# A change to a kernel

A Trainium2 kernel in raw Bass. Each change is traced through the code before it is run; then its result is given, and at the end why.

## The inputs

From the reference program:

~~~python
D_MODEL = 2048
BATCH = 1
SEQ = 512
DEPTH = 1
DEC_BATCH = 8
DEC_SEQ = 1
PAST_LEN = 1024
PAGE_SIZE = 128
HEAD_DIM = 64
N_HEADS = (D_MODEL // 2) // HEAD_DIM
N_KV = N_HEADS // 4
Q_PER_KV = N_HEADS // N_KV
ATTN_W = N_HEADS * HEAD_DIM
KV_W = 2 * N_KV * HEAD_DIM
CMP_BLOCK = 32
CMP_STRIDE = 16
CMP_R = CMP_BLOCK // CMP_STRIDE
CMP_HIDDEN = 2 * HEAD_DIM
SEL_BLOCK = 64
SEL_TOPN = 16
WINDOW = 512
SEL_Q_BLOCK = 64
WIN_Q_BLOCK = 128
SELECT_FORCE = 1.0e4
ATTN_SCALE = HEAD_DIM ** -0.5
D_INNER = D_MODEL // 2
SSM_HEAD_DIM = 64
N_SSM_HEADS = D_INNER // SSM_HEAD_DIM
N_SSM_GROUPS = 2
SSM_HEADS_PER_GROUP = N_SSM_HEADS // N_SSM_GROUPS
D_STATE = 128
CONV_W = 4
CONV_DIM = D_INNER + 2 * N_SSM_GROUPS * D_STATE
SSD_CHUNK = 256
MIX_W = ATTN_W + D_INNER
D_FF = 4 * D_MODEL
IN_SPLITS = (ATTN_W, KV_W, KV_W, KV_W, 3 * N_HEADS, D_INNER, CONV_DIM, N_SSM_HEADS)
IN_COLS = sum(IN_SPLITS)
NORM_EPS = 1e-5
kernel_name = 'nsa_ssd_parallel_hybrid_step'
~~~

The reference program's inputs, by name, type and shape:

~~~text
x_prompt: float32 [1, 512, 2048]
x_sample: float32 [8, 1, 2048]
cache_kv_cmp: float32 [1, 80, 128, 2, 4, 64]
cache_kv_sel: float32 [1, 80, 128, 2, 4, 64]
state_kv_win: float32 [1, 8, 512, 2, 4, 64]
state_conv: float32 [1, 8, 3, 1536]
state_ssm: float32 [1, 8, 16, 64, 128]
page_table: int32 [8, 8]
ln_mix: float32 [1, 2048]
w_in: float32 [1, 2048, 5184]
cmp_pe: float32 [1, 2, 32, 64]
cmp_w1: float32 [1, 2, 32, 64, 128]
cmp_b1: float32 [1, 2, 128]
cmp_w2: float32 [1, 2, 128, 64]
cmp_b2: float32 [1, 2, 64]
conv_w: float32 [1, 4, 1536]
conv_b: float32 [1, 1536]
dt_bias: float32 [1, 16]
a_log: float32 [1, 16]
d_skip: float32 [1, 16]
ssm_norm: float32 [1, 1024]
w_out: float32 [1, 2048, 2048]
ln_mlp: float32 [1, 2048]
w_up: float32 [1, 2048, 8192]
w_down: float32 [1, 8192, 2048]
ln_final: float32 [2048]
~~~

## The kernel

This version passes the check below. Parts that the changes do not touch are left out, as marked.

~~~python
from contextlib import ExitStack
import concourse.bass as bass
from concourse import mybir
F32 = mybir.dt.float32
F32R = mybir.dt.float32r
I32 = mybir.dt.int32
U32 = mybir.dt.uint32
ALU = mybir.AluOpType
ACT = mybir.ActivationFunctionType
AX = mybir.AxisListType
P = 128
D_MODEL = 2048
SEQ = 512
NB = 8
NT = SEQ + NB
HN = NT // 2
KT = D_MODEL // P
# ... lines 18 to 21 left out
HD = 64
NH = 16
NKV = 4
RPG = NH // NKV
KVW = 2 * NKV * HD
# ... lines 27 to 31 left out
DI = 1024
NG = 2
DS = 128
CONV_DIM = DI + 2 * NG * DS
MIX = 2048
# ... lines 37 to 41 left out
T_Q, T_KC, T_KS, T_KW, T_Z, T_X, T_GD = 0, 8, 12, 16, 20, 28, 40
NTILE = 41
DT0 = 64
PK, PN = 4, 256
# ... lines 46 to 48 left out
IN_PIECES = IN_BLOCKS * (KT // PK)
GD_PIECES = KT // PK
OUT_BLOCKS = D_MODEL // PN
OUT_PIECES = OUT_BLOCKS * (MIX // P // PK)
# ... lines 53 to 57 left out
OUT0 = IN_PIECES + GD_PIECES
MLP0 = OUT0 + OUT_PIECES
R_LNMIX, R_LNMLP, R_LNFIN, R_SSMN, R_CB, R_CW, R_B1, R_B2K = 0, 16, 32, 48, 56, 68, 116, 118
class Chain:
    def __init__(self, eng, sem):
        self.eng, self.sem, self.n = eng, sem, 0
    def step(self, ins):
        self.n += 1
        ins.then_inc(self.sem, 1)
        return ins
    def settle(self):
        self.eng.wait_ge(self.sem, self.n)
class Part:
    def __init__(self, sem, base):
        self.sem, self.base = sem, base
    def __call__(self, n):
        return self.sem, n + self.base
def build_program(nc, i, o):
    with ExitStack() as ctx:
        def sem(name):
            return ctx.enter_context(nc.semaphore(name))
# ... lines 79 to 96 left out
        d_ct, d_T, d_xT, d_bT, d_cb, d_st = series("d_pe_done", ("d_ct", 1), ("d_T", 2), ("d_xT", 8), ("d_bT", 2), ("d_cb", 2), ("d_st", 8))
        f_so, f_sq, f_rms = series("f_act_done", ("f_so", 2), ("f_sq", 8), ("f_rms", 2))
        f_T, f_sum = series("f_pe_done", ("f_T", 2), ("f_sum", 8))
        f_g, f_mix = series("f_dve_done", ("f_g", 8), ("f_mix", 8))
# ... lines 101 to 103 left out
        def at(name, shape, off, dt=F32):
            n = 4
            for s in shape[1:]:
                n *= s
            assert off + n <= limit, (name, off + n, limit)
            return nc.alloc_sbuf_tensor_at(name, shape, dt, offset=base + off)
        TILE = NT * 4
        M_CONST, M_RING = 0, 12288
        M_RAW, M_HI, M_LO = M_RING, M_RING + 16384, M_RING + 24576
        M0 = M_RING + 32768
        A0, A1, A2, A3, A4 = (M0 + n * KT * TILE for n in range(5))
        MF = A2 + NTILE * TILE
        ident = at("ident", [P, P], 0)
        ones = at("ones", [P, P], 512)
        pcol = at("pcol", [P, P], 1024)
# ... lines 119 to 141 left out
        PS = ctx.enter_context(nc.psum_tensor("PS", [P, 8, 512], F32))
        psf = PS[:].rearrange("p b n -> p (b n)")
# ... lines 144 to 147 left out
        cmpmask = at("cmpmask", [P, 4, 32], 9984)
# ... lines 149 to 154 left out
        valid0 = at("valid0", [P, 1], 11296)
        eps_col = at("eps_col", [P, 1], 11328)
# ... lines 157 to 179 left out
        for half in range(2):
# ... lines 181 to 186 left out
        for half in range(2):
# ... lines 188 to 346 left out
        def compress_act(e):
# ... lines 348 to 350 left out
            for t in range(N_ST):
# ... lines 352 to 358 left out
                for c in range(2):
# ... lines 360 to 362 left out
                    e.activation(hid_s[:, c, :, 0:NCMP_S], hid[:, c, :, 0:NCMP_S], ACT.Silu,
                                 bias=bias1[:, c:c + 1]).then_inc(c_silu, 1)
        def compress_dve(e):
            def outputs(t):
                e.wait_ge(c_w2, 2 * t + 1)
                for gp in range(2):
                    last = e.tensor_scalar(kc_T[:, gp, 2 * t:2 * t + 2, 0:NCMP_S],
                                           PS[:, 4, gp * P:gp * P + P].rearrange("p (b n) -> p b n", b=2)[:, :, 0:NCMP_S],
                                           pcol[:, R_B2K:R_B2K + 1], None, ALU.add)
                last.then_inc(c_kout, 1)
                e.wait_ge(c_w2, 2 * t + 2)
                e.tensor_tensor(vc[0:NCMP_S, 2 * t:2 * t + 2, :].rearrange("p b (g d) -> p (b g) d", d=HD),
                                PS[0:NCMP_S, 6, :].rearrange("p (x d) -> p x d", d=HD),
                                b2v_bc[0:NCMP_S, :].unsqueeze(1).to_broadcast([NCMP_S, 8, HD]),
                                ALU.add).then_inc(c_vout, 1)
# ... lines 378 to 410 left out
        def x_act(e, ch):
# ... lines 412 to 421 left out
            for k in range(KT):
                e.wait_ge(*x_turned(k + 1))
                s = 2 * (k % 3)
                e.activation(h_hi[:, k, :], psf[:, s * 512:s * 512 + NT], ACT.Copy,
                             scale=pcol[:, R_LNMIX + k:R_LNMIX + k + 1]).then_inc(x_hi.sem, 1)
# ... lines 427 to 476 left out
        def hi_piece(e, n, n0, uses, first=False, paired=False):
            e.wait_ge(w_land[n0 % N_RAW], 32 * uses)
            if not first:
                e.wait_ge(w_used, n - N_SPLIT + 1)
            for a, (hi, _, raw) in enumerate(split_views(n0, paired)):
                ins = e.activation(hi, raw, ACT.Copy)
            ins.then_inc(w_hi_rdy, 1)
        def lo_piece(e, n, n0, paired=False):
            e.wait_ge(w_hi_rdy, n + 1)
            for hi, lo, raw in split_views(n0, paired):
                ins = e.tensor_tensor(lo, raw, hi.bitcast(F32), ALU.subtract)
            ins.then_inc(w_lo_rdy, 1)
        def mul_piece(e, n, n0, bank, hi, lo, k0, first, last, tiles=2):
# ... lines 490 to 542 left out
        def proj_out(e, tile, bank):
            e.tensor_tensor(proj[:, tile], PS[:, bank:bank + 2, 0:HN], rstd_bc[:], ALU.mult).then_inc(g_out, 1)
# ... lines 545 to 561 left out
        def proj_pe(e):
            e.wait_ge(*x_lo(KT))
            e.wait_ge(*x_rms(1))
            def block(n, n0, bank):
                for kp in range(4):
                    mul_piece(e, n + kp, n0 + kp, bank, h_hi, h_lo, kp * PK, kp == 0, kp == 3)
            block(0, 0, 0)
            block(4, 4, 4)
            with e.Fori(1, IN_BLOCKS // 2) as it:
                for half in range(2):
                    e.wait_ge(g_out, it * 4 + (2 * half - 2))
                    block(it * 8 + 4 * half, 4 * half, 4 * half)
            e.wait_ge(g_out, 2 * IN_BLOCKS - 2)
            for kp in range(GD_PIECES):
                n = IN_PIECES + kp
                mul_piece(e, n, n, 0, h_hi, h_lo, kp * PK, kp == 0, kp == 3, tiles=1)
# ... lines 578 to 588 stand in the diff
            R_FILLS.append((kvs_tok[:, c * KVW:(c + 1) * KVW], NB,
                            [pt[:, T_KC + 4 * c + x, SEQ:NT] for x in range(4)]))
        for c in range(3):
            R_FILLS.append((xl_tok[:, c * 512:(c + 1) * 512], 3 + NB,
                            [pt[:, T_X + 4 * c + x, SEQ - 3:NT] for x in range(4)]))
        def rows_pe(e):
            e.wait_ge(g_out, NTILE)
            for f, (_, n, srcs) in enumerate(R_FILLS):
                if f >= 8:
                    e.wait_ge((r_act, r_dve)[f % 2], f // 2 - 3)
                for x, src in enumerate(srcs):
                    last = e.transpose(PS[0:n, f % 8, x * P:x * P + P], src, ident[:])
                last.then_inc(r_turned, 1)
        def rows_copy(e, par, copy, done):
            for f, (dst, n, _) in enumerate(R_FILLS):
                if f % 2 == par:
                    e.wait_ge(r_turned, f + 1)
                    copy(dst, PS[0:n, f % 8, :]).then_inc(done, 1)
        def rows_act(e):
            rows_copy(e, 0, lambda a, b: e.activation(a, b, ACT.Copy), r_act)
        def rows_dve(e):
            rows_copy(e, 1, lambda a, b: e.tensor_copy(a, b), r_dve)
            e.wait_ge(g_out, NTILE)
# ... lines 612 to 622 stand in the diff
            e.dma_start(o["kv_win_s"][0, :, WIN - 1].rearrange("b c g d -> b (c g d)"),
                        kvs_tok[:, 2 * KVW:3 * KVW]).then_inc(rows_out, 16)
# ... lines 625 to 631 stand in the diff
        segp_T = at("segp_T", [P, 8, 8, 32], A2 + T_KC * TILE)
        second_p = at("second_p", [P, 2, NKV, 32], A1 + 30720)
        hid_p = at("hid_p", [P, 2, NKV, 32], A1 + 31744)
# ... lines 635 to 644 stand in the diff
            e.wait_ge(*p_order(1))
            for cg in range(8):
                if cg >= 4:
                    e.wait_ge(*p_ev(cg - 3))
                for j in range(8):
                    last = e.transpose(PS[:, cg % 4, j * 32:j * 32 + 32],
                                       segp_ord[:, cg, 2 * j:2 * j + 2, :].rearrange("p j d -> p (j d)"),
                                       ident[0:32, 0:32])
# ... lines 653 to 671 left out
        def cmp_p_act(e):
            for c in range(2):
                e.wait_ge(*p_prod(c + 1))
                e.activation(second_p[:, c].rearrange("p g n -> p (g n)"), PS[:, 5 + 2 * c, 0:P],
                             ACT.Copy).then_inc(p_half.sem, 1)
            for c in range(2):
                e.wait_ge(*p_sum(c + 1))
                e.activation(hidp_s[:, c, :, 0:NCMP_P], hid_p[:, c, :, 0:NCMP_P], ACT.Silu,
# ... lines 680 to 685 stand in the diff
                e.tensor_copy(segp_T[:, cg], PS[:, cg % 4, 0:256].rearrange("p (j s) -> p j s", j=8)).then_inc(p_ev.sem, 1)
            for c in range(2):
                e.wait_ge(*p_prod(3 + c))
                e.wait_ge(*p_half(1 + c))
                e.tensor_tensor(hid_p[:, c, :, 0:NCMP_P],
                                PS[:, 4 + 2 * c, 0:P].rearrange("p (g n) -> p g n", n=32)[:, :, 0:NCMP_P],
                                second_p[:, c, :, 1:32], ALU.add).then_inc(p_sum.sem, 1)
            e.wait_ge(*p_w2(1))
            for gp in range(2):
                e.tensor_scalar(kcp_T[:, gp, 0:NCMP_P], PS[:, 0, gp * 32:gp * 32 + NCMP_P],
                                pcol[:, R_B2K:R_B2K + 1], None, ALU.add).then_inc(p_out.sem, 1)
            e.wait_ge(*p_w2(2))
            e.tensor_tensor(vcp[0:NCMP_P, :].rearrange("p (g d) -> p g d", d=HD),
                            PS[0:NCMP_P, 1, 0:256].rearrange("p (g d) -> p g d", d=HD),
                            b2v_bc[0:NCMP_P, :].unsqueeze(1).to_broadcast([NCMP_P, NKV, HD]),
                            ALU.add).then_inc(p_out.sem, 1)
        mixf = at("mixf", [P, KT, NT], A0)
        att = at("att", [P, 4, NH * HD], M_RING)
        gates = at("gates", [P, 4, 48], M_RING + 16384)
        gates_s = at("gates_s", [NB, 48], M_RING + 16384 + 768)
        AB = M_RING + 17408
        cm_r = at("cm_r", [P, P], AB, F32R)
        id_r = at("id_r", [P, P], AB + 512, F32R)
# ... lines 709 to 722 stand in the diff
        as_s, as_max, as_exp, as_T, as_Tsel, as_Twin, as_pv, as_out = (
            sem(n) for n in ("as_s", "as_max", "as_exp", "as_T", "as_Tsel", "as_Twin", "as_pv", "as_out"))
        def q_of(head, qt):
            g, r = head // 4, head % 4
            a = g % 2
            return pt[a * HD:a * HD + HD, T_Q + (g // 2) * 4 + r, qt * P:qt * P + P]
        def k_of(tile0, g, keys):
            a = g % 2
            return pt[a * HD:a * HD + HD, tile0 + g // 2, keys]
        def gate_pe(e):
            e.wait_ge(r_act, len(R_FILLS) // 2)
            e.wait_ge(r_dve, len(R_FILLS) // 2)
            e.wait_ge(*p_out(3))
            for qt in range(4):
                e.transpose(PS[:, 0, qt * 48:qt * 48 + 48], pt[0:48, T_GD, qt * P:qt * P + P], ident[0:48, 0:48])
            e.transpose(PS[0:NB, 0, 192:240], pt[0:48, T_GD, SEQ:NT], ident[0:48, 0:48]).then_inc(a_gT, 1)
        def gate_act(e):
            e.wait_ge(a_gT, 1)
            e.activation(gates[:], PS[:, 0, 0:192].rearrange("p (t n) -> p t n", n=48), ACT.Sigmoid).then_inc(a_gate.sem, 1)
            e.activation(gates_s[:], PS[0:NB, 0, 192:240], ACT.Sigmoid).then_inc(a_gate.sem, 1)
            e.activation(cm_r[:], cmask[:], ACT.Copy).then_inc(a_mask.sem, 1)
            e.activation(id_r[:], ident[:], ACT.Copy).then_inc(a_mask.sem, 1)
# ... lines 745 to 762 stand in the diff
                    e.wait_ge(ac_done, g)
                for x in range(16):
                    last = e.matmul(PS[:, 5 + x // 8, (x % 8) * HD:(x % 8) * HD + HD], pcT[0:NCMP_P, x, :],
                                    vcp[0:NCMP_P, g * HD:g * HD + HD], start=True, stop=True)
# ... lines 767 to 809 stand in the diff
            e.wait_ge(*a_mask(2))
            e.wait_ge(ac_done, NKV)
            def scores(u):
                h, qt = divmod(u, 4)
                if u >= 2:
                    e.wait_ge(as_exp, 2 * (u - 1))
                w = (qt + 1) * P
                for b, (kt, _) in enumerate(BR):
                    bank = 2 * (u % 2) + b
                    e.matmul(PS[:, bank, 0:w], q_of(h, qt), k_of(kt, h // 4, slice(0, w)), start=True, stop=False)
                    last = e.matmul(PS[:, bank, qt * P:w], id_r[:], cm_r[:], start=False, stop=True)
                last.then_inc(as_s, 1)
            def turn(u):
                qt = u % 4
# ... lines 824 to 831 left out
            def values(u):
                h, qt = divmod(u, 4)
# ... lines 834 to 852 left out
        def att_act(e):
            for u in range(NU):
                qt = u % 4
# ... lines 856 to 862 left out
                for b in range(2):
                    e.activation(prob[:, u % 2, b, 0:w], PS[:, 2 * (u % 2) + b, 0:w], ACT.Exp,
                                 bias=negmax[:, h % 2, 2 * qt + b:2 * qt + b + 1],
                                 accum_out=den[:, h % 2, 2 * qt + b:2 * qt + b + 1]).then_inc(as_exp, 1)
# ... lines 867 to 869 left out
        def window_turned(e, u):
# ... lines 871 to 874 left out
            e.activation(probT[:, u % 2, 1, 0:w], PS[:, 5, 0:w], ACT.Copy).then_inc(as_Twin, 1)
        def att_dve(e, ch):
            gv = gates[:].rearrange("p t (h b) -> p h t b", b=3)
            def row_max(u):
                h, qt = divmod(u, 4)
# ... lines 880 to 885 left out
            def head_out(h):
# ... lines 887 to 897 left out
                dst = att[:, :, h * HD:h * HD + HD]
                for b in range(2):
                    src = o_sc[:, h % 2].rearrange("p (t b) d -> p t b d", b=2)[:, :, b, :]
                    add = e.tensor_tensor(dst, dst, src, ALU.add)
# ... lines 902 to 933 left out
        NS = 4
# ... lines 935 to 970 left out
        def smp_sp(e):
# ... lines 972 to 975 left out
            for x in range(2 * NB):
                s, half = x % NS, x // NB
# ... lines 978 to 1003 left out
        def smp_pe(e):
# ... lines 1005 to 1042 left out
            def scores(b):
                e.wait_ge(n_ev_a, 3 * (b + 1))
                e.wait_ge(n_ev_d, 3 * (b + 1))
                s = b % 2
                for gp in range(2):
                    st, sp = b + gp == 0, b + gp == NB
                    for h in range(2):
                        e.matmul(PS[:, h, :], qz[:, gp, b, :], kT_s[:, s, gp, h * 512:h * 512 + 512], start=st, stop=sp)
                    last = e.matmul(PS[:, 4, :], qz[:, gp, b, :], kT_w[:, s, gp, :], start=st, stop=sp)
                last.then_inc(n_sc, 1)
# ... lines 1053 to 1084 left out
        def smp_copy(e, par, copy, done, between):
            for b in range(NB):
                if b >= 2:
                    e.wait_ge(n_sc, b - 1)
                for x in range(par, 6, 2):
                    f = 6 * b + x
                    e.wait_ge(n_fill, f + 1)
                    dst = (kT_s[:, b % 2, x // 2, (x % 2) * 512:(x % 2) * 512 + 512] if x < 4
# ... lines 1093 to 1108 left out
        def smp_dve(e, ch):
            e.wait_ge(n_free, 1)
            e.wait_ge(q_scaled, 1)
            for gp in range(2):
                for a in range(2):
                    rows_ = slice(a * HD, a * HD + HD)
                    dst = qz[rows_, gp].rearrange("p b n -> p (b n)")
# ... lines 1116 to 1153 left out
            e.tensor_reduce(smax[:, 2:3], PS[:, 4, :], AX.X, ALU.max, negate=True).then_inc(n_max.sem, 1)
# ... lines 1155 to 1162 left out
            e.tensor_reduce(smax[:, 1:2], pr_s[:, 0:1025], AX.X, ALU.max, negate=True).then_inc(n_max.sem, 1)
# ... lines 1164 to 1171 left out
            e.tensor_scalar(diag_n[:], ident[:], pr_s[:, 1024:1025], None, ALU.mult).then_inc(n_pd.sem, 1)
# ... lines 1173 to 1179 left out
            for half in range(2):
                for a in range(2):
                    src = (o_s[:] if a == half else PS[:, 1, 0:P])[half * HD:half * HD + HD, :]
                    for gp in range(2):
                        c0 = 8 * gp + 4 * a + half
                        e.tensor_copy(
                            mixf[half * HD:half * HD + HD, 4 * gp + 2 * a:4 * gp + 2 * a + 2, SEQ:NT],
                            src.rearrange("p (b h) -> p h b", h=NH)[:, c0:c0 + 3:2, :]).then_inc(n_mix.sem, 1)
        NC = SEQ // P
# ... lines 1189 to 1221 left out
        so = at("so", [P, 8, DS], A1 + 12288)
        ssm_rms = at("ssm_rms", [P, 2, NT], A2 + (T_X + 8) * TILE)
        d_cld, d_selv, d_dt = (
            sem(n) for n in ("d_cld", "d_selv", "d_dt"))
        d_xdte, d_stc = (
            sem(n) for n in ("d_xdte", "d_stc"))
        h_bc, h_min, h_ebc, h_dec, h_m, h_ce, h_y, h_out = (
            sem(n) for n in ("h_bc", "h_min", "h_ebc", "h_dec", "h_m", "h_ce", "h_y", "h_out"))
        e_diag, e_bc, e_bcs, e_new, e_rd, e_y = (
            sem(n) for n in ("e_diag", "e_bc", "e_bcs", "e_new", "e_rd", "e_y"))
# ... lines 1232 to 1238 stand in the diff
                e.dma_start(st_s[:, b % 2], i["state_ssm"][0, b].rearrange("(k h) p n -> (h p) k n", h=2))\
# ... lines 1240 to 1245 stand in the diff
            for x in range(2):
                e.wait_ge(e_st[x], 16 * NB // 2)
            e.wait_ge(f_out, 16)
        def store_state(e, b):
            e.wait_ge(e_new, b + 1)
            e.dma_start(o["ssm_s"][0, b].rearrange("(k h) p n -> (h p) k n", h=2), st_s[:, b % 2]).then_inc(e_st[b % 2], 16)
        def ssd_pool(e, ch):
# ... lines 1253 to 1256 left out
            e.affine_select(out=sel_h[R], in_=sel_h[R], compare_op=ALU.is_equal, fill=0.0, base=0,
                            pattern=[[-1, NH], [0, P]], channel_multiplier=1).then_inc(d_selv, 1)
# ... lines 1259 to 1262 left out
            for h in range(NH):
                e.wait_ge(h_ebc, h + 1)
                if h >= HS:
                    e.wait_ge(h_y, h + 1 - HS)
                e.tensor_tensor(ce[:, h % HS], ebc[:, h % HS], xa[:, 10 + h // 8, 0:SEQ], ALU.mult).then_inc(h_ce, 1)
# ... lines 1268 to 1277 left out
        def dt_dve(e, ch):
# ... lines 1279 to 1283 left out
            e.tensor_scalar(u, ex, 1.0, None, ALU.add).then_inc(d_e.sem, 1)
# ... lines 1285 to 1305 left out
            for c in range(NC):
                e.tensor_tensor_scan(acs[R, c * P:c * P + P], sp[1][R, 0:P], a[:, c * P:c * P + P], 0.0,
                                     ALU.mult, ALU.add).then_inc(d_acs.sem, 1)
            e.wait_ge(*d_acs(NC))
# ... lines 1310 to 1328 left out
        def ssd_dve(e, ch):
# ... lines 1330 to 1336 left out
            for f in range(2 * NC):
                c, half = f // 2, f % 2
# ... lines 1339 to 1349 left out
            for c in range(NC):
# ... lines 1351 to 1359 left out
                for g in range(NG):
                    e.wait_ge(*d_st(2 * c + g + 1))
                    dst = st[:, c, g * 512:g * 512 + 512]
# ... lines 1363 to 1397 left out
        def ssd_prep_act(e, b):
# ... lines 1399 to 1407 left out
            if b:
                for k in CONV_AT[b]:
                    e.wait_ge(*d_conv(k + 1))
                    e.activation(xa[:, k, :], c_tmp[:, k % 2, :], ACT.Silu,
                                 bias=pcol[:, R_CB + k:R_CB + k + 1]).then_inc(d_xa.sem, 1)
# ... lines 1413 to 1431 left out
        def ssd_pe(e):
# ... lines 1433 to 1442 left out
            for f in range(2 * NC):
                c, half = f // 2, f % 2
# ... lines 1445 to 1464 left out
            for c in range(NC):
                e.wait_ge(d_xdte, c + 1)
                for g in range(NG):
                    if c:
                        e.wait_ge(d_stc, 2 * c)
                    e.matmul(PS[:, 2 + g, :], b_tok[:, c, g * DS:g * DS + DS], xdte[:, g * 512:g * 512 + 512],
                             start=True, stop=True).then_inc(d_st.sem, 1)
# ... lines 1472 to 1474 left out
            def spread(h):
                if h >= HS:
                    e.wait_ge(h_ebc, h + 1 - HS)
                e.matmul(PS[:, SPREAD_BANK[h % HS], :], sel_h[R, h, :], acs[R, :], start=True, stop=True).then_inc(h_bc, 1)
# ... lines 1479 to 1484 left out
            for h in range(NH):
# ... lines 1486 to 1491 left out
                if h == 0:
                    e.wait_ge(d_stc, 2 * NC)
# ... lines 1494 to 1502 left out
                last.then_inc(h_y, 1)
# ... lines 1504 to 1509 left out
        def step_act(e, b):
# ... lines 1511 to 1513 left out
            e.activation(bcs[:, b % 2].rearrange("p x n -> p (x n)"), PS[:, 2 + b % 2, :],
                         ACT.Copy).then_inc(e_bcs, 1)
# ... lines 1516 to 1521 left out
        def step_diag(e, b):
            if b:
                e.wait_ge(e_bc, b + 1)
            e.tensor_tensor(diag_b[:], ident[:].unsqueeze(1).to_broadcast([P, 4, P]),
                            xa[:, 8:12, SEQ + b:SEQ + b + 1].to_broadcast([P, 4, P]), ALU.mult).then_inc(e_diag, 1)
        def step_state(e, ch, b):
# ... lines 1528 to 1535 left out
            e.tensor_tensor(s, s, tmp_s[:], ALU.add).then_inc(e_new, 1)
# ... lines 1537 to 1540 left out
            e.tensor_reduce(ys[:, :, b], tmp_s[:], AX.X, ALU.add).then_inc(e_y, 1)
        def step_last(e, ch):
            e.wait_ge(e_y, NB)
            for k in range(8):
                ch.step(e.scalar_tensor_tensor(out=mixf[:, 8 + k, SEQ:NT], in0=xa[:, k, SEQ:NT],
                                               scalar=dskip[:, k:k + 1], in1=ys[:, k, :], op0=ALU.mult, op1=ALU.add))
            ch.settle()
        def ssd_end_pe(e):
            e.wait_ge(d_stc, 2 * NC)
            e.wait_ge(h_ebc, NH)
            for k in range(8):
                last = e.transpose(PS[:, k // 4, (k % 4) * P:(k % 4) * P + P], st[:, NC - 1, k * P:k * P + P], ident[:])
# ... lines 1553 to 1565 stand in the diff
                e.wait_ge(*f_T(x + 1))
                e.activation(so[:, 4 * x:4 * x + 4, :].rearrange("p k n -> p (k n)"), PS[:, x, :],
                             ACT.Copy).then_inc(f_so.sem, 1)
            for k in range(8):
                e.wait_ge(*f_g(k + 1))
# ... lines 1571 to 1594 stand in the diff
        mix_lo = at("mix_lo", [P, KT, NT], A2, F32R)
        h2_hi = at("h2_hi", [P, KT, NT], A4, F32R)
        h2_lo = at("h2_lo", [P, KT, NT], A0, F32R)
        ssq_a = at("ssq_a", [P, NT], 4096)
        sq2 = at("sq2", [P, 2, NT], 4096 + TILE)
        u_hi = at("u_hi", [P, FC // P, NT], A1, F32R)
        u_lo = at("u_lo", [P, FC // P, NT], A1 + FC // P * TILE, F32R)
        relu = at("relu", [P, 2, 2, HN], A2)
        sqr = at("sqr", [P, 2, NT], A2 + 2 * TILE)
        y_0 = at("y_0", [P, KT, NT], A4)
        y_out = at("y_out", [P, 4, D_MODEL], A0)
        ys_out = at("ys_out", [NB, D_MODEL], A2 + 16384)
        xr_ld = sem("xr_ld")
        r_pe, r_acc, m_hi, m_lo, o_hi, o_lo, o_sq, o_sum, o_pe, o_rms, o_rstd = (
            sem(n) for n in ("r_pe", "r_acc", "m_hi", "m_lo", "o_hi", "o_lo", "o_sq", "o_sum", "o_pe", "o_rms",
                             "o_rstd"))
        G_OUT0 = NTILE
# ... lines 1612 to 1626 stand in the diff
                    n = OUT0 + 4 * blk + kp
# ... lines 1628 to 1649 stand in the diff
            for h in range(2):
# ... lines 1651 to 1672 stand in the diff
                e.activation(h2_hi[:, k, :], xf[:, k, :], ACT.Copy,
                             scale=pcol[:, R_LNMLP + k:R_LNMLP + k + 1]).then_inc(o_hi, 1)
                if k >= 2:
# ... lines 1676 to 1686 stand in the diff
                    for m in range(2):
                        residual(e, 2 * blk + m, 4 * (blk % 2) + 2 * m)
                    for k in (2 * blk, 2 * blk + 1):
                        e.wait_ge(o_hi, k + 1)
                        e.scalar_tensor_tensor(out=h2_lo[:, k, :], in0=xf[:, k, :],
                                               scalar=pcol[:, R_LNMLP + k:R_LNMLP + k + 1],
                                               in1=h2_hi[:, k, :].bitcast(F32), op0=ALU.mult,
                                               op1=ALU.subtract).then_inc(o_lo, 1)
            e.wait_ge(o_rms, 1)
            e.reciprocal(rstd_bc[:], rstd_bc[:]).then_inc(o_rstd, 1)
        def residual(e, tile, bank):
            e.tensor_tensor(x_acc[:, tile], PS[:, bank:bank + 2, 0:HN], x_acc[:, tile], ALU.add).then_inc(g_out, 1)
        def out_pool(e):
            for k in range(KT):
# ... lines 1701 to 1703 left out
                else:
                    e.wait_ge(o_sum, k)
                    e.tensor_tensor(ssq_a[:], ssq_a[:], sq2[:, k % 2, :], ALU.add).then_inc(o_sum, 1)
# ... lines 1707 to 1730 left out
        def mlp_pe(e):
            e.wait_ge(o_lo, KT)
            e.wait_ge(o_rms, 1)
            with e.Fori(0, N_CHUNK) as c:
                n0, g0 = c * CHUNK_PIECES + MLP0, c * G_CHUNK + G_MLP0
                with e.Fori(0, UP_BLOCKS // 2) as it:
                    for half in range(2):
                        e.wait_ge(g_out, g0 + it * 4 + (2 * half - 2))
# ... lines 1739 to 1741 left out
                with e.Fori(0, DOWN_BLOCKS // 2) as it:
                    for half in range(2):
                        e.wait_ge(g_out, g0 + it * 4 + (2 * half - 2 + FC // P))
                        for kp in range(2):
                            z = 2 * half + kp
                            e.wait_ge(g_out, g0 + 4 * (kp + 1))
# ... lines 1748 to 1819 left out
        def final_act(e, blk):
            for k in (2 * blk, 2 * blk + 1):
                e.wait_ge(g_out, G_LAST + k + 1)
                e.wait_ge(o_sum, KT + k - 1)
                e.activation(sq2[:, k % 2, :], xf[:, k, :], ACT.Square).then_inc(o_sq, 1)
                e.activation(y_0[:, k, :], xf[:, k, :], ACT.Copy,
                             scale=pcol[:, R_LNFIN + k:R_LNFIN + k + 1]).then_inc(y_0rdy, 1)
        def final_pool(e):
            e.wait_ge(o_pe, 1)
            for k in range(KT):
                e.wait_ge(o_sq, KT + k + 1)
                if k == 0:
                    e.tensor_copy(ssq_a[:], sq2[:, 0, :]).then_inc(o_sum, 1)
                else:
                    e.wait_ge(o_sum, KT + k)
                    e.tensor_tensor(ssq_a[:], ssq_a[:], sq2[:, k % 2, :], ALU.add).then_inc(o_sum, 1)
# ... lines 1836 to 1839 left out
        def final_pe(e):
            e.wait_ge(g_out, G_LAST + KT)
            e.wait_ge(o_sum, 2 * KT)
# ... lines 1843 to 1846 left out
            e.wait_ge(y_0rdy, KT)
# ... lines 1848 to 1854 left out
        def final_out(e, par, copy, done):
            for f, (t, q) in enumerate(Y_FILLS):
                if f % 2 == par:
                    n = P if t < 4 else NB
                    dst = y_out[:, t, q * 512:q * 512 + 512] if t < 4 else ys_out[:, q * 512:q * 512 + 512]
                    e.wait_ge(y_T, f + 1)
                    copy(dst, PS[0:n, f % 6, :], y_rstd[0:n, t:t + 1]).then_inc(done, 1)
        def final_act2(e):
            e.wait_ge(y_rs, 1)
            e.activation(y_rms[:, 0:4], PS[:, 7, 0:4], ACT.Sqrt, scale=1.0 / D_MODEL, bias=eps_col[:]).then_inc(y_col, 1)
            e.activation(y_rms[0:NB, 4:5], PS[0:NB, 7, 4:5], ACT.Sqrt, scale=1.0 / D_MODEL,
                         bias=eps_col[0:NB, :]).then_inc(y_col, 1)
# ... lines 1867 to 1869 left out
        def final_dve(e):
            e.wait_ge(y_col, 2)
            e.reciprocal(y_rstd[:, 0:4], y_rms[:, 0:4]).then_inc(y_ready, 1)
            e.reciprocal(y_rstd[0:NB, 4:5], y_rms[0:NB, 4:5]).then_inc(y_ready, 1)
# ... lines 1874 to 1884 left out
        @block.sync
        def _(e):
            const_sp(e)
            x_sp(e)
            proj_sp(e)
            rows_sp(e)
# ... lines 1891 to 1897 stand in the diff
            final_sp(e)
            e.wait_ge(win_out, 16 * NB)
        @block.gpsimd
        def _(e):
            ch = Chain(e, pool_ch)
            const_pool(e, ch)
# ... lines 1904 to 1987 left out
~~~

## The check

Each version is built for the chip and then run in the instruction-level simulator with its race detector on. The run must end, and the outputs must be finite and agree with the reference within bounds. A version can fail by a data race, a semaphore race, a deadlock, NaN or inf, wrong values, a read of memory that it has not written, or a refusal by the build. The simulator fills memory that was never written with NaN and refuses most reads of bytes that still belong to an earlier tile. The race detector takes semaphore waits and drains, with what follows from them, as order. Queue order serves between TensorE's matmuls and transposes, except in the row-tile case below; on another engine it does not order a compute instruction's write after an earlier compute instruction's read, whatever the distance. It also counts as data races, when nothing orders them, two engines on one PSUM bank and 32-partition quadrant, reads included; two matmuls from different row tiles of one tiling mode into one bank and quadrant; and two Pool instructions in which different Q7 cores both read or both write the same 16 partitions, the cores being counted from each operand's start partition. A wait on an engine's compute instruction covers its earlier compute instructions. Most reads of SBUF or PSUM bytes last written under another tensor's name are refused, padding included.

## Change 1, to the kernel above

~~~diff
--- before.py
+++ after.py
@@ -578,11 +578,12 @@
         kv_tok = at("kv_tok", [P, 4, 3 * KVW], A1)
         kvs_tok = at("kvs_tok", [NB, 3 * KVW], A1 + 24576)
         xl_tok = at("xl_tok", [3 + NB, CONV_DIM], M_HI)
+        cmp_rows_out = sem("cmp_rows_out")
         r_turned, r_act, r_dve, q_scaled, rows_out = (
             sem(n) for n in ("r_turned", "r_act", "r_dve", "q_scaled", "rows_out"))
         R_FILLS = []
-        for t in range(4):
-            for c in range(3):
+        for c in range(3):
+            for t in range(4):
                 R_FILLS.append((kv_tok[:, t, c * KVW:(c + 1) * KVW], P,
                                 [pt[:, T_KC + 4 * c + x, t * P:t * P + P] for x in range(4)]))
         for c in range(3):
@@ -612,11 +613,14 @@
             e.tensor_scalar(pt[:, T_Q:T_Q + 8, :], pt[:, T_Q:T_Q + 8, :], HD ** -0.5, None,
                             ALU.mult).then_inc(q_scaled, 1)
         def rows_sp(e):
-            e.wait_ge(r_act, len(R_FILLS) // 2)
-            e.wait_ge(r_dve, len(R_FILLS) // 2)
             for c, name in enumerate(("kv_cmp_p", "kv_sel_p", "kv_win_p")):
+                if c < 2:
+                    e.wait_ge(r_act, (2, len(R_FILLS) // 2)[c])
+                    e.wait_ge(r_dve, (2, len(R_FILLS) // 2)[c])
                 e.dma_start(o[name].rearrange("a b (t p) c g d -> p (a b t) (c g d)", p=P),
-                            kv_tok[:, :, c * KVW:(c + 1) * KVW]).then_inc(rows_out, 16)
+                            kv_tok[:, :, c * KVW:(c + 1) * KVW]).then_inc(rows_out if c else cmp_rows_out, 16)
+                if c == 0:
+                    cmp_p_load(e)
             for c, name in enumerate(("kv_cmp_s", "kv_sel_s")):
                 e.dma_start(o[name].rearrange("a b t c g d -> (a b t) (c g d)"),
                             kvs_tok[:, c * KVW:(c + 1) * KVW]).then_inc(rows_out, 16)
@@ -625,7 +629,7 @@
             e.dma_start(o["conv_p"][0, 0], xl_tok[0:3, :]).then_inc(rows_out, 16)
             e.dma_start(o["conv_s"][0, :, 2], xl_tok[3:3 + NB, :]).then_inc(rows_out, 16)
             e.dma_start(o["conv_s"][0, :, 0:2], i["state_conv"][0, :, 1:3]).then_inc(rows_out, 16)
-        N_ROWS_OUT = 9
+        N_ROWS_OUT = 8
         segp = at("segp", [32, STRIDE, 8, HD], A0)
         segp_ord = at("segp_ord", [32, 8, STRIDE, HD], M_RING)
         w1p = at("w1p", [P, 2, 16, CHID], A0)
@@ -635,10 +639,11 @@
         hidp_s = at("hidp_s", [P, 2, NKV, 32], MF + 9216)
         p_ld = sem("p_ld")
         w1p_ld = sem("w1p_ld")
-        def cmp_p_sp(e):
-            e.wait_ge(rows_out, 16 * N_ROWS_OUT)
+        def cmp_p_load(e):
+            e.wait_ge(cmp_rows_out, 16)
             e.dma_start(segp[:].rearrange("s j c d -> s (j c d)"),
                         o["kv_cmp_p"].rearrange("a b (s j) c g d -> (a b s) (j c g d)", j=STRIDE)).then_inc(p_ld, 16)
+        def cmp_p_sp(e):
             e.wait_ge(*p_order(1))
             e.dma_start(w1p[:], i["cmp_w1"].rearrange("a c (l j) d f -> (a j d) c l f", j=2)).then_inc(w1p_ld, 16)
         def cmp_p_pe(e):
@@ -680,6 +685,7 @@
                              bias=bias1[:, c:c + 1]).then_inc(p_silu.sem, 1)
         def cmp_p_dve(e):
             e.wait_ge(p_ld, 16)
+            e.wait_ge(rows_out, 16 * N_ROWS_OUT)
             e.tensor_copy(segp_ord[:].rearrange("p c j d -> p j c d"), segp[:]).then_inc(p_order.sem, 1)
             for cg in range(8):
                 e.wait_ge(*p_turned(cg + 1))
@@ -709,14 +715,14 @@
         prob = at("prob", [P, 2, 2, SEQ], A0)
         probT = at("probT", [P, 2, 2, SEQ], A0 + 8192)
         o_sc = at("o_sc", [P, 2, 8, HD], A0 + 16384)
-        pc = at("pc", [P, 16, 32], A0 + 20480)
-        pc_e = at("pc_e", [P, 16, 32], A0 + 22528)
+        pc = [at(f"pc{x}", [P, 16, 32], (A0 + 20480, A0)[x]) for x in range(2)]
+        pc_e = [at(f"pc_e{x}", [P, 16, 32], (A0 + 22528, A0 + 2048)[x]) for x in range(2)]
         pcT = at("pcT", [32, 16, P], A0 + 24576)
         negmax = at("negmax", [P, 2, 8], AB + 1024)
         den = at("den", [P, 2, 8], AB + 1088)
         fac = at("fac", [P, 2, 8], AB + 1152)
         rec = at("rec", [P, 2, 8], AB + 1216)
-        cmx, cden, crec, cfac = (at(n, [P, 16], AB + 1280 + 64 * z) for z, n in enumerate(("cmx", "cden", "crec", "cfac")))
+        cmx, cden, crec, cfac = (at(n, [P, 2, 16], AB + 1280 + 128 * z) for z, n in enumerate(("cmx", "cden", "crec", "cfac")))
         a_gT = sem("a_gT")
         ac_s, ac_sub, ac_exp, ac_p, ac_T, ac_Tc, ac_o, ac_done = (
             sem(n) for n in ("ac_s", "ac_sub", "ac_exp", "ac_p", "ac_T", "ac_Tc", "ac_o", "ac_done"))
@@ -745,18 +751,22 @@
         def att_cmp_pe(e):
             e.wait_ge(*a_gate(2))
             e.wait_ge(q_scaled, 1)
-            for g in range(NKV):
+            def scores(g):
                 a = g % 2
-                if g:
-                    e.wait_ge(ac_sub, g)
+                if g >= 2:
+                    e.wait_ge(ac_sub, g - 1)
                 for r in range(4):
                     for qt in range(4):
-                        last = e.matmul(PS[:, 0, (r * 4 + qt) * 32:(r * 4 + qt) * 32 + 32], q_of(4 * g + r, qt),
+                        last = e.matmul(PS[:, 7 * a, (r * 4 + qt) * 32:(r * 4 + qt) * 32 + 32], q_of(4 * g + r, qt),
                                         kcp_T[a * HD:a * HD + HD, g // 2, :], start=True, stop=True)
                 last.then_inc(ac_s, 1)
+            scores(0)
+            for g in range(NKV):
+                if g + 1 < NKV:
+                    scores(g + 1)
                 e.wait_ge(ac_p, g + 1)
                 for x in range(16):
-                    last = e.transpose(PS[0:32, 1 + x // 4, (x % 4) * P:(x % 4) * P + P], pc_e[:, x, :], ident[:])
+                    last = e.transpose(PS[0:32, 1 + x // 4, (x % 4) * P:(x % 4) * P + P], pc_e[g % 2][:, x, :], ident[:])
                 last.then_inc(ac_T, 1)
                 e.wait_ge(ac_Tc, g + 1)
                 if g:
@@ -767,43 +777,58 @@
                 last.then_inc(ac_o, 1)
         def att_cmp_dve(e, ch):
             gv = gates[:].rearrange("p t (h b) -> p h t b", b=3)
-            for g in range(NKV):
+            def shifted(g):
+                p, mx = pc[g % 2], cmx[:, g % 2]
                 e.wait_ge(ac_s, g + 1)
-                s = PS[:, 0, :].rearrange("p (r t n) -> p r t n", r=4, t=4)
-                for r in range(4):
-                    ch.step(e.tensor_tensor(pc[:, 4 * r:4 * r + 4, :], s[:, r], cmpmask[:], ALU.add))
+                ch.step(e.tensor_tensor(p[:].rearrange("p (r t) n -> p r (t n)", r=4),
+                                        PS[:, 7 * (g % 2), :].rearrange("p (r x) -> p r x", r=4),
+                                        cmpmask[:].rearrange("p t n -> p (t n)").unsqueeze(1)
+                                        .to_broadcast([P, 4, P]), ALU.add))
                 ch.settle()
-                ch.step(e.tensor_reduce(cmx[:], pc[:], AX.X, ALU.max))
+                ch.step(e.tensor_reduce(mx, p[:], AX.X, ALU.max))
                 ch.settle()
-                e.tensor_tensor(pc[:], pc[:], cmx[:].unsqueeze(2).to_broadcast([P, 16, 32]),
-                                ALU.subtract).then_inc(ac_sub, 1)
+                e.tensor_tensor(p[:], p[:], mx.unsqueeze(2).to_broadcast([P, 16, 32]), ALU.subtract).then_inc(ac_sub, 1)
+            def normed(g):
+                p, dn, rc, fc = pc_e[g % 2], cden[:, g % 2], crec[:, g % 2], cfac[:, g % 2]
                 e.wait_ge(ac_exp, g + 1)
-                ch.step(e.tensor_reduce(cden[:], pc_e[:], AX.X, ALU.add))
+                ch.step(e.tensor_reduce(dn, p[:], AX.X, ALU.add))
                 ch.settle()
-                ch.step(e.reciprocal(crec[:], cden[:]))
+                ch.step(e.reciprocal(rc, dn))
                 ch.settle()
-                ch.step(e.tensor_tensor(cfac[:].rearrange("p (r t) -> p r t", t=4),
-                                        crec[:].rearrange("p (r t) -> p r t", t=4),
+                ch.step(e.tensor_tensor(fc.rearrange("p (r t) -> p r t", t=4), rc.rearrange("p (r t) -> p r t", t=4),
                                         gv[:, 4 * g:4 * g + 4, :, 0], ALU.mult))
                 ch.settle()
-                ch.step(e.tensor_scalar(cfac[:, 0:16:4], cfac[:, 0:16:4], valid0[:, 0:1], None, ALU.mult))
+                ch.step(e.tensor_scalar(cfac[:, g % 2, 0:16:4], cfac[:, g % 2, 0:16:4], valid0[:, 0:1], None, ALU.mult))
                 ch.settle()
-                e.tensor_tensor(pc_e[:], pc_e[:], cfac[:].unsqueeze(2).to_broadcast([P, 16, 32]),
-                                ALU.mult).then_inc(ac_p, 1)
-                e.wait_ge(ac_T, g + 1)
-                e.tensor_copy(pcT[:], PS[0:32, 1:5, :].rearrange("p b (x n) -> p (b x) n", n=P)).then_inc(ac_Tc, 1)
-                e.wait_ge(ac_o, g + 1)
-                for half in range(2):
-                    dst = att[:, :, (4 * g + 2 * half) * HD:(4 * g + 2 * half + 2) * HD]
-                    last = e.tensor_copy(dst.rearrange("p t (r d) -> p r t d", r=2),
-                                         PS[:, 5 + half, :].rearrange("p (r t d) -> p r t d", r=2, t=4))
-                last.then_inc(ac_done, 1)
+                e.tensor_tensor(p[:], p[:], fc.unsqueeze(2).to_broadcast([P, 16, 32]), ALU.mult).then_inc(ac_p, 1)
+            shifted(0)
+            for g in range(NKV):
+                if g + 1 < NKV:
+                    shifted(g + 1)
+                normed(g)
+                if g:
+                    outputs(e, g - 1)
+            outputs(e, NKV - 1)
+        def outputs(e, g):
+            e.wait_ge(ac_o, g + 1)
+            for half in range(2):
+                dst = att[:, :, (4 * g + 2 * half) * HD:(4 * g + 2 * half + 2) * HD]
+                last = e.tensor_copy(dst.rearrange("p t (r d) -> p r t d", r=2),
+                                     PS[:, 5 + half, :].rearrange("p (r t d) -> p r t d", r=2, t=4))
+            last.then_inc(ac_done, 1)
         def att_cmp_act(e):
-            for g in range(NKV):
-                e.wait_ge(ac_sub, g + 1)
+            for g in range(NKV + 1):
+                if g < NKV:
+                    e.wait_ge(ac_sub, g + 1)
+                    if g >= 2:
+                        e.wait_ge(ac_T, g - 1)
+                    e.activation(pc_e[g % 2][:], pc[g % 2][:], ACT.Exp).then_inc(ac_exp, 1)
                 if g:
                     e.wait_ge(ac_T, g)
-                e.activation(pc_e[:], pc[:], ACT.Exp).then_inc(ac_exp, 1)
+                    if g >= 2:
+                        e.wait_ge(ac_o, g - 1)
+                    e.activation(pcT[:], PS[0:32, 1:5, :].rearrange("p b (x n) -> p (b x) n", n=P), ACT.Copy)\
+                     .then_inc(ac_Tc, 1)
         NU = NH * 4
         BR = ((T_KS, KVW), (T_KW, 2 * KVW))
         def att_pe(e):
@@ -1232,7 +1257,11 @@
         e_ld, e_st = ([sem(f"{n}{x}") for x in range(2)] for n in ("e_ld", "e_st"))
         f_out = sem("f_out")
         def ssd_sp(e):
+            x_again(e, 0)
+            x_again(e, 1)
             for b in range(NB):
+                if b == 2:
+                    x_again(e, 2)
                 if b >= 2:
                     e.wait_ge(e_st[b % 2], 16 * (b // 2))
                     e.wait_ge(e_rd, b - 1)
@@ -1240,6 +1269,7 @@
                  .then_inc(e_ld[b % 2], 16)
                 if b:
                     store_state(e, b - 1)
+            x_again(e, 3)
             store_state(e, NB - 1)
             e.wait_ge(*f_so(2))
             e.dma_start(o["ssm_p"][0, 0].rearrange("(k h) p n -> (h p) k n", h=2), so[:]).then_inc(f_out, 16)
@@ -1553,13 +1583,18 @@
                 if k % 4 == 3:
                     last.then_inc(f_T.sem, 1)
             e.wait_ge(h_out, 8)
+            e.wait_ge(xr_ld, 16 * 5)
+            e.wait_ge(*f_so(2))
             for k in range(8):
+                turn_x(e, 2 * k)
+                turn_x(e, 2 * k + 1)
                 e.wait_ge(*f_sq(k + 1))
                 g = k // 4
                 for h in range(2):
                     last = e.matmul(PS[:, 4 + 2 * g + h, 0:HN], ones[:], sqb[:, k % 2, h * HN:h * HN + HN],
                                     start=(k % 4 == 0), stop=(k % 4 == 3))
                 last.then_inc(f_sum.sem, 1)
+            turn_x(e, KT)
         sqb = at("sqb", [P, 2, NT], A1)
         def ssd_end_act(e, ch):
             for x in range(2):
@@ -1571,24 +1606,34 @@
                 if k >= 2:
                     e.wait_ge(*f_sum(k - 1))
                 e.activation(sqb[:, k % 2, :], mixf[:, 8 + k, :], ACT.Square).then_inc(f_sq.sem, 1)
-            for g in range(NG):
-                e.wait_ge(*f_sum(4 * (g + 1)))
-                e.activation(ssm_rms[:, g].rearrange("p (h n) -> p h n", h=2), PS[:, 4 + 2 * g:6 + 2 * g, 0:HN],
-                             ACT.Sqrt, scale=1.0 / (DI // NG), bias=eps_col[:]).then_inc(f_rms.sem, 1)
+                for x in (2 * k, 2 * k + 1):
+                    if 4 < x < 12:
+                        e.wait_ge(*f_g(x - 3))
+                    take_x(e, x)
+            take_x(e, KT)
+            e.wait_ge(f_out, 16)
+            for x in range(2):
+                e.wait_ge(e_st[x], 16 * NB // 2)
+            e.wait_ge(*f_sum(8))
+            for k in range(8):
+                mix_high(e, k)
+        def norm_rms(e, g):
+            e.activation(ssm_rms[:, g].rearrange("p (h n) -> p h n", h=2), PS[:, 4 + 2 * g:6 + 2 * g, 0:HN],
+                         ACT.Sqrt, scale=1.0 / (DI // NG), bias=eps_col[:]).then_inc(f_rms.sem, 1)
         def ssd_end_dve(e, ch):
             for k in range(8):
                 e.wait_ge(*f_z(k + 1))
                 e.tensor_tensor(mixf[:, 8 + k, :], mixf[:, 8 + k, :], pt[:, T_Z + k, :], ALU.mult).then_inc(f_g.sem, 1)
-            for g in range(NG):
-                e.wait_ge(*f_rms(g + 1))
-                ch.step(e.reciprocal(ssm_rms[:, g], ssm_rms[:, g]))
-                ch.settle()
-                for k in range(4 * g, 4 * g + 4):
-                    e.scalar_tensor_tensor(out=mixf[:, 8 + k, :], in0=mixf[:, 8 + k, :],
-                                           scalar=pcol[:, R_SSMN + k:R_SSMN + k + 1], in1=ssm_rms[:, g],
-                                           op0=ALU.mult, op1=ALU.mult).then_inc(f_mix.sem, 1)
-        x_r = at("x_r", [P, 4, D_MODEL], A2)
-        xs_r = at("xs_r", [NB, D_MODEL], A1 + 20480)
+        def normed_groups(e, ch, g):
+            e.wait_ge(*f_rms(g + 1))
+            ch.step(e.reciprocal(ssm_rms[:, g], ssm_rms[:, g]))
+            ch.settle()
+            for k in range(4 * g, 4 * g + 4):
+                e.scalar_tensor_tensor(out=mixf[:, 8 + k, :], in0=mixf[:, 8 + k, :],
+                                       scalar=pcol[:, R_SSMN + k:R_SSMN + k + 1], in1=ssm_rms[:, g],
+                                       op0=ALU.mult, op1=ALU.mult).then_inc(f_mix.sem, 1)
+        x_r = [at(f"x_r{t}", [P, D_MODEL], off) for t, off in enumerate((A2, A2 + 8192, M_RING + 24576, MF))]
+        xs_r = at("xs_r", [4 * NB, D_MODEL // 4], A2 + T_GD * TILE)
         x_acc = at("x_acc", [P, KT, 2, HN], A3)
         xf = x_acc[:].rearrange("p t h n -> p t (h n)")
         mix_hi = at("mix_hi", [P, KT, NT], A1, F32R)
@@ -1612,15 +1657,14 @@
         G_MLP0 = G_OUT0 + KT
         G_CHUNK = FC // P + KT
         w_o, w_u, w_d = i["w_out"][0], i["w_up"][0], i["w_down"][0]
-        def x_again(e):
-            for t in (0, 1):
-                e.dma_start(x_r[:, t, :], i["x_prompt"][0, t * P:t * P + P, :]).then_inc(xr_ld, 16)
+        def x_again(e, t):
+            if t == 2:
+                e.wait_ge(*d_st(2 * NC))
+                e.dma_start(xs_r[:], i["x_sample"].rearrange("b t (q n) -> (b t q) n", q=4)).then_inc(xr_ld, 16)
+            elif t == 3:
+                e.wait_ge(h_bc, NH)
+            e.dma_start(x_r[t][:], i["x_prompt"][0, t * P:t * P + P, :]).then_inc(xr_ld, 16)
         def out_sp(e):
-            e.wait_ge(h_y, NH)
-            e.wait_ge(*f_g(1))
-            for t in (2, 3):
-                e.dma_start(x_r[:, t, :], i["x_prompt"][0, t * P:t * P + P, :]).then_inc(xr_ld, 16)
-            e.dma_start(xs_r[:], i["x_sample"].rearrange("b t d -> (b t) d")).then_inc(xr_ld, 16)
             e.wait_ge(*f_T(2))
             for blk in range(OUT_BLOCKS):
                 for kp in range(4):
@@ -1628,22 +1672,16 @@
                     src = pair_src(w_o, kp * PK, slice(blk * PN, blk * PN + PN))
                     load_piece(e, n, n, [(w_raw[:, n % N_RAW, 2 * y:2 * y + 2, :], src[y]) for y in range(2)])
         def out_pe(e):
-            e.wait_ge(xr_ld, 16 * 5)
-            e.wait_ge(*f_so(2))
-            for k in range(KT):
-                s = 2 * (k % 2)
-                if k >= 2:
-                    e.wait_ge(r_acc, k - 1)
-                for t in range(4):
-                    e.transpose(PS[:, s, t * P:t * P + P], x_r[:, t, k * P:k * P + P], ident[:])
-                e.transpose(PS[:, s + 1, 0:NB], xs_r[:, k * P:k * P + P], ident[0:NB, 0:NB]).then_inc(r_pe, 1)
-            e.wait_ge(r_acc, KT)
-            e.wait_ge(m_lo, KT)
+            e.wait_ge(r_acc, KT + 1)
             for blk in range(OUT_BLOCKS):
                 if blk >= 2:
                     e.wait_ge(g_out, G_OUT0 + 2 * (blk - 1))
                 for kp in range(4):
                     n = OUT0 + 4 * blk + kp
+                    if blk == 0:
+                        e.wait_ge(m_lo, PK * (kp + 1))
+                    elif (blk, kp) == (1, 0):
+                        e.wait_ge(*f_rms(2))
                     mul_piece(e, n, n, 4 * (blk % 2), mix_hi, mix_lo, kp * PK, kp == 0, kp == 3)
             e.wait_ge(g_out, G_MLP0 - 2)
             e.wait_ge(o_sum, KT)
@@ -1651,22 +1689,44 @@
                 last = e.matmul(PS[:, h, 0:HN], ones[:], ssq_a[:, h * HN:h * HN + HN], start=True, stop=True)
             last.then_inc(o_pe, 1)
         def out_act(e):
-            e.wait_ge(h_y, NH)
-            e.wait_ge(*f_g(8))
-            for k in range(KT):
-                e.wait_ge(r_pe, k + 1)
-                s = 2 * (k % 2)
-                e.activation(xf[:, k, :], psf[:, s * 512:s * 512 + NT], ACT.Copy).then_inc(r_acc, 1)
-            e.wait_ge(*f_mix(8))
-            e.wait_ge(f_out, 16)
-            for k in range(KT):
-                e.activation(mix_hi[:, k, :], mixf[:, k, :], ACT.Copy).then_inc(m_hi, 1)
-            for n in range(OUT_PIECES + 2):
+            for n in range(2):
+                hi_piece(e, OUT0 + n, n, OUT0 // 4 + 1)
+            for g in range(NG):
+                norm_rms(e, g)
+            for k in range(8):
+                e.wait_ge(*f_mix(k + 1))
+                mix_high(e, 8 + k)
+            for n in range(2, OUT_PIECES + 2):
                 hi_piece(e, OUT0 + n, n, (OUT0 + n) // 4 + 1)
                 if n >= 5 and n % 4 == 1:
                     normed_act(e, n // 4 - 1)
             e.wait_ge(o_pe, 1)
             e.activation(rstd_bc[:], PS[:, 0:2, 0:HN], ACT.Sqrt, scale=1.0 / D_MODEL, bias=eps_col[:]).then_inc(o_rms, 1)
+        def turn_x(e, k):
+            if k >= 4:
+                e.wait_ge(r_acc, k - 3)
+            if k < KT:
+                for t in range(4):
+                    last = e.transpose(PS[:, k % 4, t * P:t * P + P], x_r[t][:, k * P:k * P + P], ident[:])
+            else:
+                for j in range(4):
+                    last = e.transpose(PS[:, k % 4, j * 32:j * 32 + 32], xs_r[:, j * P:j * P + P], ident[0:32, 0:32])
+            last.then_inc(r_pe, 1)
+        def take_x(e, k):
+            e.wait_ge(r_pe, k + 1)
+            if k < KT:
+                e.activation(xf[:, k, 0:SEQ], PS[:, k % 4, :], ACT.Copy).then_inc(r_acc, 1)
+            else:
+                for q in range(4):
+                    last = e.activation(xf[:, 4 * q:4 * q + 4, SEQ:NT],
+                                        PS[:, k % 4, 0:P].rearrange("p (j b q) -> p j b q", j=4, q=4)[:, :, :, q],
+                                        ACT.Copy)
+                last.then_inc(r_acc, 1)
+        def mix_high(e, k):
+            e.activation(mix_hi[:, k, :], mixf[:, k, :], ACT.Copy).then_inc(m_hi, 1)
+        def mix_low(e, k):
+            e.wait_ge(m_hi, k + 1)
+            e.tensor_tensor(mix_lo[:, k, :], mixf[:, k, :], mix_hi[:, k, :].bitcast(F32), ALU.subtract).then_inc(m_lo, 1)
         def normed_act(e, blk):
             for k in (2 * blk, 2 * blk + 1):
                 e.wait_ge(g_out, G_OUT0 + k + 1)
@@ -1676,11 +1736,15 @@
                     e.wait_ge(o_sum, k - 1)
                 e.activation(sq2[:, k % 2, :], xf[:, k, :], ACT.Square).then_inc(o_sq, 1)
         def out_dve(e, ch):
-            for k in range(KT):
-                e.wait_ge(m_hi, k + 1)
-                e.tensor_tensor(mix_lo[:, k, :], mixf[:, k, :], mix_hi[:, k, :].bitcast(F32),
-                                ALU.subtract).then_inc(m_lo, 1)
-            for n in range(OUT_PIECES + 2):
+            for k in range(8):
+                mix_low(e, k)
+            for n in range(2):
+                lo_piece(e, OUT0 + n, n)
+            for g in range(NG):
+                normed_groups(e, ch, g)
+            for k in range(8, KT):
+                mix_low(e, k)
+            for n in range(2, OUT_PIECES + 2):
                 lo_piece(e, OUT0 + n, n)
                 if n >= 5 and n % 4 == 1:
                     blk = n // 4 - 1
@@ -1891,7 +1955,6 @@
             cmp_p_sp(e)
             smp_sp(e)
             e.wait_ge(*n_mix(8))
-            x_again(e)
             ssd_sp(e)
             out_sp(e)
             mlp_sp(e)
~~~

### Trace

1. Hunks in order.
- Rows: `R_FILLS` becomes c-major; new `cmp_rows_out`; `rows_sp` stores and reloads the cmp slice early; `N_ROWS_OUT` 9→8; `cmp_p_load` split out; `cmp_p_dve` gains a `rows_out` wait.
- Compressed attention: `pc`, `pc_e` doubled (second copies at A0, A0+2048), `cmx..cfac` doubled, scores in bank 0 or 7, `pcT` copy moved to ACT, loops pipelined.
- `ssd_sp`: four `x_again` calls. `ssd_end_*`: `turn_x`/`take_x`, rms moved out, `mix_high` early. `x_r` becomes four tensors, `xs_r` is [32, 512] in the T_GD tile.
- `out_*`: waits reshuffled, pieces 0 and 1 split early.

2. Row fills. There are 12+3+3=18, 9 per parity. Fills 0..3 are the cmp slice, so `r_act`≥2 (fills 0, 2) and `r_dve`≥2 (1, 3) cover it. For f=8 the wait f//2-3=1 covers fill 0; for f=17 it is 5, fill 9. `rows_out` now counts sel_p, win_p, two `_s`, win_s, conv_p and two conv_s: 8. The constant agrees.

3. Is `segp` (A0, 32768 bytes) loaded too early? It waits `cmp_rows_out` 16, which follows fills that follow `g_out` NTILE, so the projection matmuls are over. The DRAM read follows the full completion count of the store, as the Trainium skill's DMA page requires. `segp_ord` (M_RING, 32768 bytes) overlaps `xl_tok` at M_HI, still being read by conv stores; `e.wait_ge(rows_out, 16 * N_ROWS_OUT)` on DVE precedes that write.

4. Second copies. `pc1` is A0..A0+2048, `pc_e1` ends at A0+4096, where `w1p` stood. Its matmul readers end before `p_out(3)`, awaited in `gate_pe`. `prob` later takes the same bytes; `att_pe` waits `ac_done` 4 before scores, and the exp there consumes those scores. Statistics end at AB+1280+512 = AB+1792; no printed tensor of this phase lies there.

5. Pipeline run. PE: scores(0), scores(1), `ac_p` 1. DVE: shifted 0 and 1, normed(0) on `ac_exp` 1. ACT: exp 0, exp 1, then `ac_T` 1, copy, `ac_Tc` 1. PE g=1: scores(2) needs `ac_sub` 1, present; then `ac_p` 2. DVE trip 1: shifted(2), normed(1), outputs(0). ACT g=2: `ac_sub` 3, `ac_T` 1, exp 2, `ac_T` 2, `ac_o` 1. PE g=2: scores(3) needs `ac_sub` 2. ACT g=4 needs `ac_T` 4 and `ac_o` 3. No cycle.

6. Overwrites there. shifted(2) rewrites `pc[0]`: normed(0) waited `ac_exp` 1, and ACT's exp had waited `ac_sub` 1, so the same-engine read of `cmx[0]` is covered too. exp 2 rewrites `pc_e[0]` after `ac_T` 1. `pcT` for g-1 waits `ac_o` g-1, the matmuls of g-2. Banks 1..4 are rewritten only after `ac_Tc`; banks 5, 6 after `ac_done`. Could two row tiles meet in a score bank? Bank 0 always has a=0, bank 7 always a=1. Only one tensor input of the mask add is in PSUM, and its views are all [128, 4, 128].

7. Loads of x. `x_r0`, `x_r1` fill A2..A2+16384 at the old place after `n_mix` 8. `x_r2` is M_RING+24576, 8192 bytes, after eight `d_st`; `x_r3` is MF, after 16 `h_bc`. Who last reads those bytes? The allocations of `b_tok`, `xdte` and `sel_h` are left out; the waits fit their last matmul readers. `xs_r` uses partitions 0..31 of tile 40, whose printed rows 0:48 were read by the gate transposes.

8. Can SP block itself? `x_again(e, 2)` sits before load 2 and needs `d_st` 8; the printed d_st loop waits `d_xdte` and `d_stc`, not a step. `x_again(e, 3)` waits `h_bc` 16 after all loads and stores 0..6; only store 7 is delayed, and no load needs that one. Where PE interleaves the steps is left out, so a residual doubt stays. `xr_ld` gets 5×16, as awaited.

9. `turn_x`/`take_x`. Bank k%4; k=4 waits `r_acc` 1, k=16 waits 13, the taker of tile 12. Banks 0 and 1 held the state transposes, awaited by `f_so(2)`. PE k turns 2k, 2k+1 before `f_sq(k+1)`; ACT squares, then takes them. At k=2 turn 4 needs take 0, from ACT trip 0. No cycle.

10. Does `take_x` overwrite live z? A3 = A2+16 tiles, so xf tile x lies on pt tile 16+x; z tile k is x=4+k. `f_g(x-3)` covers it; x=4 comes after `f_g(3)`. Tiles 12..15 come after `f_g(7)`. The last take, which writes the sample columns of every tile, follows `f_g(8)`. `xs_r` columns are j*32+4b+q, and tile 4q+j receives [j, b]: correct order.

11. `mix_high` writes A1 over `sqb` and `so`: `f_sum(8)`, `f_out` 16 and both `e_st` at 64 precede. `mix_lo` covers A2 over `x_r0/1`, only after `m_hi`, hence after `r_pe` 17.

12. M_LO is `x_r2`: DVE's `lo_piece` waits `w_hi_rdy`, raised by ACT after that same `r_pe` 17. `out_sp` lost `h_y` and `f_g(1)`: `f_T(2)` is a later PE instruction than every `h_y`, so it covers them, and covers the `st` transposes. DVE readers of the raw ring after `e_new` would be exposed, but the moved x loads were what those waits stood beside; allocations are left out.

13. Out phase. OUT0=84; pieces 0 and 1 have uses 22, as (84+n)//4+1. ACT: hi 0, 1, then rms; DVE: mix_low 0..7, lo 0, 1, then the groups. PE piece 0 needs `m_lo` 4, piece 2 needs 12. ACT's hi 2 waits for piece 0 used, which needs nothing later. Block 1 writes banks 4..7 after `f_rms(2)`; block 0 uses 0..3 after `r_acc` 17. The series counters keep their order: f_so, f_sq, f_rms and f_g, f_mix.

14. Weighing: no fault follows from printed lines. The riskiest new access is `take_x` writing A3 over z, closed by `e.wait_ge(*f_g(x - 3))`. Residual risk is in the left-out allocations under `x_r2`, `x_r3` and M_RING. The forecast is a pass.

Verdict before the run: it passes the check (chance of passing: 77 in 100).

### Result

The version passed the check.

## Why change 1 passed

A near version deadlocked:

~~~text
DeadlockException: Deadlock detected!
simulate(): machine quiescent with 62 timeline(s) still parked — deadlock:
  core 0 I-1094: parked on SemWait { wait: SyncWait { sync_type: semaphore, id: 179, ant_name: Some("att_rdy"), wait_mode: sem_ge_imm, wait_value: Some(1), wait_reg: None }, receive_overhead_ns: 35 }
  core 0 I-1617: parked on SemWait { wait: SyncWait { sync_type: semaphore, id: 103, ant_name: Some("p_pe_done"), wait_mode: sem_ge_imm, wait_value: Some(9), wait_reg: None }, receive_overhead_ns: 8 }
[cut]
~~~

From that version to this one:

~~~diff
--- before.py
+++ after.py
@@ -630,5 +630,5 @@
             e.dma_start(o["conv_s"][0, :, 2], xl_tok[3:3 + NB, :]).then_inc(rows_out, 16)
             e.dma_start(o["conv_s"][0, :, 0:2], i["state_conv"][0, :, 1:3]).then_inc(rows_out, 16)
-        N_ROWS_OUT = 9
+        N_ROWS_OUT = 8
         segp = at("segp", [32, STRIDE, 8, HD], A0)
         segp_ord = at("segp_ord", [32, 8, STRIDE, HD], M_RING)
~~~

The place most easily broken is the semaphore count behind the moved store. `rows_sp` now sends its first store to another semaphore: `.then_inc(rows_out if c else cmp_rows_out, 16)`. That leaves eight stores on `rows_out`: `kv_sel_p`, `kv_win_p`, `kv_cmp_s`, `kv_sel_s`, `kv_win_s`, one to `conv_p` and two to `conv_s`. They total 8 × 16 = 128, and `N_ROWS_OUT = 8` makes `cmp_p_dve` wait for exactly 128.

The near version kept `N_ROWS_OUT = 9`, which asks for 144. Before the change nine stores fed the semaphore, so 9 was right there. With eight, DVE stops at `e.wait_ge(rows_out, 16 * N_ROWS_OUT)`, `p_order` never rises, and both `cmp_p_pe` and `cmp_p_sp` wait on `p_order(1)`.

The message fits. A wait for `p_pe_done` at 9 is likely ACT's `p_prod(1)` behind eight `p_turned` steps; that series definition is left out. The parked wait on `att_rdy` belongs to unprinted code, likely downstream. The printed part of the message does not show the `rows_out` wait itself.

The deciding rule comes from the code: a wait above the sum of all increments never passes. The message confirms the deadlock.

The trace in hindsight. Step 2 decided the case: it listed the eight remaining stores and matched them to the constant. Recounted, 2 prompt, 2 sample, 1 window and 3 convolution stores make 8.

Steps 7, 8 and 12 rested on left-out allocations and step code, as they said; step 4 on allocations, step 13 on the unprinted `N_SPLIT`. The pass settles, for the simulator, the doubts about the bytes under `x_r2`, `x_r3` and M_RING and about SP blocking itself; on a chip they are not run.

To carry over. When a change moves one DMA's completion to another semaphore, recount every increment left on the old one and compare the total with each wait on it.
